# Two-layer trunk with pooling, attention and gated convolutional feed-forward layers

A Trainium2 kernel in Tile, and a series of changes to it. Each change is traced through the code, then its result is given.

The kernel turns every projection into a list of units, most with a weight quad loaded on the sync queue, split into high and low float32r parts and multiplied on the tensor engine; a post drains the banks after a group's last unit. `later` postpones vector, scalar, DMA and attention matmul work by a number of units, so that normalisation, convolution and attention run beside the weight stream. Ordinary groups accumulate in up to four of the eight `ps` banks; token-major groups use `t0` and `t1`, and with `seven` also `s2` and `s3` for a seven-product scheme over sums of activation quarters. Activations live in tagged pools with few slots (`xc` 7, `h` 5, `vt` 1), so the place of a call in the unit list decides when a slot passes on. Data dependences are tracked by Tile, and the kernel runs under `tc.manual_schedule()`.

## The inputs

The reference program's inputs, by name, type and shape:

~~~text
x: float32 [1, 256, 2048]
pool_w_in: float32 [1, 2048, 2048]
pool_w_grp: float32 [1, 4, 512, 512]
pool_scale: float32 [1, 2048]
pool_w_out: float32 [1, 2048, 2048]
attn_w_q: float32 [1, 2048, 2048]
attn_w_o: float32 [1, 2048, 2048]
shared_w_k: float32 [2048, 2048]
shared_w_v: float32 [2048, 2048]
ffn_w_up: float32 [2, 2048, 11008]
ffn_conv_w: float32 [2, 3, 11008]
ffn_conv_b: float32 [2, 11008]
ffn_w_down: float32 [2, 5504, 2048]
ln1_g: float32 [2, 2048]
ln1_b: float32 [2, 2048]
ln2_g: float32 [2, 2048]
ln2_b: float32 [2, 2048]
~~~

## The kernel

This version passes the check below. Parts that the changes do not touch are left out, as marked.

~~~python
import math
from contextlib import ExitStack
import concourse.bass as bass
import concourse.tile as tile
from concourse import mybir
from concourse._compat import with_exitstack
from concourse.masks import make_identity
F32 = mybir.dt.float32
F32R = mybir.dt.float32r
I32 = mybir.dt.int32
AF = mybir.ActivationFunctionType
OP = mybir.AluOpType
AX = mybir.AxisListType
D = 2048
T = 256
P = 128
NQ = 4
FF = 5504
NF = FF // P
ALPHA = 4.0 ** 0.25
EPS = 1e-5
SP_AHEAD = 3
WARM = 5
WARM2 = 2
LD_AHEAD = 5
NEG = -1e30
@with_exitstack
def trunk(ctx: ExitStack, tc: tile.TileContext, x, pool_w_in, pool_w_grp, pool_scale, pool_w_out,
# ... lines 29 to 31 left out
    V, A, PE = nc.vector, nc.scalar, nc.tensor
    ctx.enter_context(tc.manual_schedule())
    const = ctx.enter_context(tc.tile_pool(name="const", bufs=1))
    rawp = ctx.enter_context(tc.tile_pool(name="rawp", bufs=3))
    wp = ctx.enter_context(tc.tile_pool(name="wp", bufs=SP_AHEAD + 1))
    xcp = ctx.enter_context(tc.tile_pool(name="xcp", bufs=7))
    hp = ctx.enter_context(tc.tile_pool(name="hp", bufs=5))
    lnp = ctx.enter_context(tc.tile_pool(name="lnp", bufs=1))
    psp = ctx.enter_context(tc.tile_pool(name="psp", bufs=8, space=bass.MemoryType.PSUM))
    def bank(nm):
        return psp.tile([P, 512], F32, name=nm, tag="ps")
# ... lines 43 to 46 left out
    def pieces(i, nk):
        return [slice(k, k + 1) for k in range(nk)] if i < 4 else [slice(0, nk)]
    def do_load(i, part=None):
        src = units[i][0]
        if src is None:
            return
        nk, n = src.shape[0] // P, src.shape[1]
        if not part:
            raw[i] = rawp.tile([P, nk, n], F32, name=f"raw{i}", tag="raw")
        rows = src.rearrange("(k p) n -> p k n", p=P)
        ks = pieces(i, nk)
        for s in ks if part is None else ks[1:] if part else ks[:1]:
            nc.sync.dma_start(raw[i][:, s], rows[:, s])
    def do_split(i):
# ... lines 61 to 64 left out
        wh[i] = wp.tile(shape, F32R, name=f"wh{i}", tag="wh")
        wl[i] = wp.tile(shape, F32R, name=f"wl{i}", tag="wl")
# ... lines 67 to 72 left out
    def split_sums(i, kind):
        h = wh[i] = wp.tile([P, 4, 512], F32R, name=f"wh{i}", tag="wh")
        l = wl[i] = wp.tile([P, 4, 512], F32R, name=f"wl{i}", tag="wl")
# ... lines 76 to 92 left out
    def ahead(i):
        while state["loaded"] < min(len(units), i + LD_AHEAD + 1):
            do_load(state["loaded"])
            state["loaded"] += 1
        n = max(0, min(i - 1, SP_AHEAD) if i > 2 else 0)
        while state["split"] < min(len(units), i + n + 1):
            do_split(state["split"])
            state["split"] += 1
    def later(n, fn):
        if n == 0:
            fn()
        else:
            pending.append([n, fn])
# ... lines 106 to 123 left out
    XW = T + 2
# ... lines 125 to 150 left out
    def group(w, r0s, c0, ncol, xqs, post, mode="ab", mids=(), shifted=False):
        ps = []
        for j, (r0, nr) in enumerate(r0s):
            last = j == len(r0s) - 1
            units.append((w[r0:r0 + nr, c0:c0 + ncol],
                          mm_quad(xqs[j], ps, j == 0, last, mode, mids[j] if j < len(mids) else None, shifted),
                          (lambda: post(ps)) if last else None))
    def group_tm(w, r0s, c0, ncol, xqs, post, apart=False, seven=(), early=None):
        ps, held = [], []
        def leave():
            early(*ps[2:4])
        def opened():
            ps.extend([bank("t0"), bank("t1")])
            if seven:
                ps.extend([bank("s2"), bank("s3")])
        opening, closing = (min(seven), max(seven)) if seven else (None, None)
        def mk_seven(kind, j):
# ... lines 168 to 172 left out
                def a(k, t):
                    return lambda hl, kk: x[:, k + kk, hl, t * P:t * P + P]
                def sm(i):
                    return lambda hl, kk: sums[i][hl][:, kk, :]
# ... lines 177 to 189 left out
            return go
        def go_t(h, l, q, t, j, to=None, c=slice(0, 512)):
            nk = h.shape[1]
            s = slice(t * P, t * P + P)
            to = ps[t] if to is None else to
            for k in range(nk):
                xh, xl = q[:, k, 0, s], q[:, k, 1, s]
                PE.matmul(to, xh, h[:, k, c], start=j == 0 and k == 0, stop=False)
                PE.matmul(to, xh, l[:, k, c], start=False, stop=False)
                PE.matmul(to, xl, h[:, k, c], start=False, stop=j == len(r0s) - 1 and k == nk - 1)
# ... lines 200 to 219 left out
        def done():
            if not apart:
                post(0, ps[0])
                if len(seven) < len(r0s):
                    post(1, ps[1])
                else:
                    post(1, ps[1], 0)
                for y, z in ST.pop("onto", ()):
                    nc.gpsimd.dma_start(y, z, accum_op=OP.add)
# ... lines 229 to 236 left out
    def quad_tile(nm):
        return xcp.tile([P, 4, 2, XW], F32R, name=nm, tag="xc")
    def lo_part(dst, src, n):
        V.tensor_tensor(dst[:, 0:n, 1, :T], src, dst[:, 0:n, 0, :T].bitcast(F32), OP.subtract)
    def split_act(dst, src):
        n = src.shape[1]
        A.copy(dst[:, 0:n, 0, :T], src)
        lo_part(dst, src, n)
    rows4 = [(512 * j, 512) for j in range(4)]
    pools = {}
    H, XC, XP, ST = {}, {}, {}, {}
    vec, cvec, gbx = [], [], {}
    ident = const.tile([P, P], F32, name="ident")
    onesd = const.tile([P, P], F32, name="onesd")
    neg1 = const.tile([P, P], F32R, name="neg1")
    ones4 = const.tile([P, P], F32R, name="ones4")
    epst = const.tile([P, 1], F32, name="epst")
    inv = const.tile([P, 1, 16], F32, name="inv")
    cnt = const.tile([P, 3, P], F32, name="cnt")
    negm = const.tile([P, 3, P], F32, name="negm")
    xsrcs = [lambda j=j: XC[j] for j in range(4)]
    psrcs = [lambda j=j: XP[j] for j in range(4)]
    def resid_last(c, first, lay, which, after):
        def post(ps):
            for m in range(4):
# ... lines 262 to 282 left out
    def square(q, m):
        if m == 0:
            ST["sq"] = lnp.tile([P, 4, T], F32, name="sq", tag="sq")
        A.activation(ST["sq"][:, m:m + 2], H[q][:, m:m + 2], AF.Square)
    def fold(src, acc, nm, dt=F32):
        t2 = lnp.tile([P, 2, T], F32, name="fold2", tag="fold2")
        V.tensor_tensor(t2, src[:, 0:2, :], src[:, 2:4, :], OP.add)
        t1 = lnp.tile([P, T], dt, name=nm, tag=nm if acc is None and dt == F32 else "f1")
        V.tensor_tensor(t1, t2[:, 0, :], t2[:, 1, :], OP.add)
        if acc is None:
            return t1
        V.tensor_tensor(acc, acc, t1, OP.add)
        return acc
    def folds(q):
        ST["S"] = fold(H[q], ST["S"], "S")
        ST["Q"] = fold(ST["sq"], ST["Q"], "Q")
    def stats(q):
        square(q, 0)
        square(q, 2)
        folds(q)
    def shift(s, first, lay, which):
        ps = bank("shift")
        PE.matmul(ps[:, :T], ones4, s, start=True, stop=True)
        cs = lnp.tile([P, T], F32R, name="cs", tag="cs")
# ... lines 307 to 310 left out
        def one():
            V.tensor_tensor(H[0], H[0], cb, OP.subtract)
            if first:
                pre(1)
            stats(0)
        def two():
            xp(0, lay, which)
            if first:
                pre(2)
                pre(3)
        def pre(q):
            V.scalar_tensor_tensor(H[q], H[q], ALPHA, cb, op0=OP.mult, op1=OP.subtract)
        later(1, one)
        later(2, two)
    def xp(q, lay, which):
        g0 = 32 * which
        XP[q] = t = quad_tile("xp")
        for m in range(4):
            g = vec[lay][:, g0 + 4 * q + m:g0 + 4 * q + m + 1]
            A.activation(t[:, m, 0, :T], H[q][:, m, :], AF.Copy, scale=g)
            V.scalar_tensor_tensor(t[:, m, 1, :T], H[q][:, m, :], g, t[:, m, 0, :T].bitcast(F32),
                                   op0=OP.mult, op1=OP.subtract)
        A.copy(t[:, :, :, T:], gbx[lay, which][:, 4 * q:4 * q + 4].bitcast(F32))
    def chain(ps, lay, which, after):
        PE.matmul(ps[:, :T], onesd, ST["S"], start=True, stop=True)
        PE.matmul(ps[:, T:], onesd, ST["Q"], start=True, stop=True)
        rm = lnp.tile([P, 4, T], F32, name="rm", tag="sq")
# ... lines 338 to 346 left out
        def norm(q):
            V.tensor_tensor(H[q], H[q], rb, OP.mult)
            V.tensor_tensor(H[q], H[q], mb, OP.subtract)
        def affine(q):
            XC[q] = quad_tile("xc")
            for m in range(4):
                j = 4 * q + m
                A.activation(H[q][:, m, :], H[q][:, m, :], AF.Identity,
                             scale=vec[lay][:, g0 + j:g0 + j + 1], bias=vec[lay][:, g0 + 16 + j:g0 + 17 + j])
            A.copy(XC[q][:, :, 0, :T], H[q])
        def lo(q):
            lo_part(XC[q], H[q], 4)
            if after is not None:
                later((8, 11, 14, 17)[q], lambda: after(q))
        norm(0)
# ... lines 362 to 368 left out
    def norm_evac(ps, nb, dst):
        wgb = lnp.tile([P, 4, 2], F32, name="wgb", tag="wgb", bufs=2)
        for m in range(nb):
            A.copy(wgb[:, m, :], ps[m][:, T:XW])
        for m0 in range(0, nb, 2):
            ts = [(m, dst(m)) for m in range(m0, min(nb, m0 + 2))]
            for m, t in ts:
                V.tensor_tensor(t, ps[m][:, :T], ST["rs"], OP.mult)
            for m, t in ts:
                V.scalar_tensor_tensor(t, ST["mr"], wgb[:, m, 0:1], t, op0=OP.mult, op1=OP.subtract)
                A.activation(t, t, AF.Identity, scale=-1.0, bias=wgb[:, m, 1:2])
    def turns(mark, n, nb):
        a, b = units[mark:mark + n], units[mark + n:mark + n + nb]
        units[mark:mark + n + nb] = a[:n - 1] + b[:1] + a[n - 1:] + b[1:]
    def add_last(w, rows, srcs, first, lay, which, after=None):
        for c in range(4):
            group(w, rows, 512 * c, 512, srcs, resid_last(c, first, lay, which, after),
                  mode="a" if c == 3 else "ab", shifted=c > 0 and not first)
    PADW = 16
    pooled_q, mixed_q = {}, {}
    def pool_post(g):
        def post(ps):
            pp = pools["pool"]
            w = 2 << g
            p = pools["pb"][g % 2]
            for m in range(4):
                A.copy(p[:, m, PADW:], ps[m][:, :T])
                if g < 3:
                    V.tensor_tensor(p[:, m, PADW:], p[:, m, PADW:], ps[m][:, T:], OP.add)
            cur, lo, sh = p, 0, 1
            while sh < w:
                nxt = pp.tile([P, 4, PADW + T], F32, name="sw", tag="sw", bufs=2)
                V.tensor_tensor(nxt[:, :, lo + sh:], cur[:, :, lo + sh:], cur[:, :, lo:PADW + T - sh], OP.add)
                cur, lo, sh = nxt, lo + sh, 2 * sh
            po = pp.tile([P, 4, PADW + T], F32, name="po", tag="sw", bufs=2)[:, :, :T]
            n = w - 1
            e = pp.tile([P, 4, 16], F32, name="edge", tag="edge", bufs=2)
# ... lines 406 to 409 left out
            def two():
                pooled_q[g] = quad_tile("pooled")
                split_act(pooled_q[g], po)
            later(1, two)
        return post
    def grp_post(g):
        def post(ps):
            mixed_q[g] = t = quad_tile("mixed")
            for m in range(4):
                sc = vec[0][:, 64 + 4 * g + m:65 + 4 * g + m]
                A.activation(t[:, m, 0, :T], ps[m][:, :T], AF.Copy, scale=sc)
                V.scalar_tensor_tensor(t[:, m, 1, :T], ps[m][:, :T], sc, t[:, m, 0, :T].bitcast(F32),
                                       op0=OP.mult, op1=OP.subtract)
        return post
    XIN = {}
    def x_quad(q, halves=(0, 1)):
        xin = XIN
        if halves[0] == 0:
            H[q] = hp.tile([P, 4, T], F32, name="h", tag="h")
            XC[q] = quad_tile("xc")
        for half in halves:
            ps = bank("xT")
            for kk in range(2):
                for t in range(2):
                    k = 2 * half + kk
                    PE.transpose(ps[:, kk * T + t * P:kk * T + t * P + P], xin[q, t][:, k * P:(k + 1) * P], ident)
            pv2 = ps.rearrange("p (k t) -> p k t", k=2)
            s = slice(2 * half, 2 * half + 2)
            A.copy(XC[q][:, s, 0, :T], pv2)
            V.tensor_tensor(XC[q][:, s, 1, :T], pv2, XC[q][:, s, 0, :T].bitcast(F32), OP.subtract)
            before.setdefault(min(q + 1, 3), []).append(lambda s=s, pv2=pv2: A.copy(H[q][:, s, :], pv2))
    def add_in(g, mids=()):
        group(pool_w_in[0], rows4, 512 * g, 512, xsrcs, pool_post(g), mode="a" if g == 3 else "ab", mids=mids)
    def add_grp(g):
        group(pool_w_grp[0, g], [(0, 512)], 0, 512, [lambda: pooled_q[g]], grp_post(g), mode="a")
# ... lines 445 to 451 left out
    add_grp(1)
    mark = len(units)
    add_last(pool_w_out[0], [(512 * j, 512) for j in (3, 2, 1, 0)], [lambda j=j: mixed_q[j] for j in (3, 2, 1, 0)],
             True, 0, 0, after=lambda q: to_tokens(q))
    outs = units[mark:]
    del units[mark:]
    units.extend(outs[:2])
    add_grp(0)
    units.extend([outs[2], outs[4], outs[3]] + outs[5:])
    marks.append(len(units))
    def ffn(lay):
        w_up, w_dn = ffn_w_up[lay], ffn_w_down[lay]
        gq, gates, xs = {}, {}, {}
        chunks = [(0, 3), (3, 6), (6, 8), (8, 11)]
        every = (0, 1, 2, 3)
        sevens = {q: every for q in range(8)}
        sevens[0] = sevens[3] = (2, 3)
        sets = {0: "C", 1: "A", 2: "B", 3: "C", 4: "A", 5: "B", 6: "A", 7: "CB"[lay], 9: "A"}
        if lay == 1:
            sevens[9] = (0, 2)
        else:
            sevens[7] = (0, 1)
        free, done, own_at = {}, {}, {}
        def pads():
            u = pools["ffn"].tile([P, 4, 2 + T], F32, name="u", tag="t4")
            V.memset(u[:, :, 0:2], 0.0)
            return u
        def evac(ps, nb, mode):
            u = pads()
            if mode == "x":
                norm_evac(ps, nb, lambda m: u[:, m, 2:])
                return u
            for m in range(nb):
                A.copy(u[:, m, 2:], ps[m][:, T:])
                V.tensor_tensor(u[:, m, 2:], u[:, m, 2:], ps[m][:, :T], OP.add)
            return u
        def conv(u, blk0, nb, then, quick=False):
            cv = cvec[lay]
            c = pools["ffn"].tile([P, 4, T], F32, name="c", tag="t4")
            for m in range(nb):
                j = blk0 + m
                A.activation(c[:, m, :], u[:, m, 2:], AF.Identity, scale=cv[:, 2, j:j + 1], bias=cv[:, 3, j:j + 1])
            def tap(i, to):
                for m in range(nb):
                    j = blk0 + m
                    A.activation(to[:, m, :], u[:, m, i:i + T], AF.Copy, scale=cv[:, i, j:j + 1])
                V.tensor_tensor(c[:, :nb], c[:, :nb], to[:, :nb], OP.add)
            def second():
                tap(1, pools["ffn"].tile([P, 4, T], F32, name="a", tag="t4"))
            def third():
                tap(0, u[:, :, 0:T])
                then(c)
            for n, fn in ((1, second), (2, third)):
                later(0 if quick else n, fn)
        def gate_post(q, nb, mode):
            def post(ps):
                later(2 if mode == "x" else 0, lambda: gate_chain(q, nb, mode, ps))
            return post
        def gate_chain(q, nb, mode, ps):
                u = evac(ps, nb, mode)
                def gated(c):
                    def three():
                        A.activation(c[:, :nb], c[:, :nb], AF.Silu)
                        gates[q] = c
                    later(1, three)
                later(1, lambda: conv(u, 4 * q, nb, gated))
        def left_sums(q, s):
            where = sets[q]
            fp = pools["ffn"]
            pool, tag = {"A": (lnp, "sq"), "B": (hp, "h"), "C": (fp, "xsc")}[where]
            two = pool.tile([P, 2, 2, 2, P], F32R, name="xs01", tag=tag, bufs=1 if where == "C" else None)
            def apart():
                return [lnp.tile([P, 2, P], F32R, name=f"xs3{nm}", tag=nm) for nm in ("S", "Q")]
            if where == "B":
                one = apart()
            else:
                one = fp.tile([P, 2, 2, P], F32R, name="xs2", tag="xs" if where == "A" else "xsd", bufs=1)
                one = [one[:, 0], one[:, 1]]
            if len(sevens[q]) < 4 and q not in own_at:
                own = apart()
            else:
                own = [gq[q][:, 0:2, hl, P:T] for hl in range(2)]
            xs[q] = [[two[:, i, hl] for hl in range(2)] for i in range(2)] + [one, own]
            a11, a12, a21, a22 = (s[:, k:k + 2, t * P:t * P + P] for k, t in ((0, 0), (2, 0), (0, 1), (2, 1)))
            f = pools["ffn"].tile([P, 4, 2 + T], F32, name="f", tag="t4")[:, :, :T]
            d = [f[:, i].rearrange("p (k t) -> p k t", k=2) for i in range(4)]
            V.tensor_tensor(d[0], a21, a22, OP.add)
            V.tensor_tensor(d[1], d[0], a11, OP.subtract)
            V.tensor_tensor(d[2], a21, a11, OP.subtract)
            if q not in own_at:
                V.tensor_tensor(d[3], a12, d[1], OP.subtract)
            def rest():
                both = f[:, 0:2].rearrange("p s (k t) -> p s k t", k=2)
                halve([((two[:, :, 0], two[:, :, 1]), both), (one, d[2])] + [(own, d[3])] * (q not in own_at))
            def halve(vs):
                for v, src in vs:
                    A.copy(v[0], src)
                for v, src in vs:
                    V.tensor_tensor(v[1], src, v[0].bitcast(F32), OP.subtract)
            def last():
                f = pools["ffn"].tile([P, 4, 2 + T], F32, name="f", tag="t4")[:, :, :T]
                d = [f[:, i].rearrange("p (k t) -> p k t", k=2) for i in range(2)]
                for hl in range(2):
                    V.tensor_tensor(d[hl], gq[q][:, 2:4, hl, :P].bitcast(F32), two[:, 1, hl].bitcast(F32), OP.subtract)
                V.tensor_tensor(d[0], d[0], d[1], OP.add)
                halve([(own, d[0])])
            later(1, rest)
            if q in own_at:
                at(own_at[q], last)
        def val_post(q, nb, mode):
            def post(ps):
                later(1 if q == 0 else 0, lambda: val_chain(q, nb, mode, ps))
            return post
        def val_chain(q, nb, mode, ps):
            u = evac(ps, nb, mode)
            def valued(c):
                s = gates.pop(q)
                V.tensor_tensor(s[:, :nb], s[:, :nb], c[:, :nb], OP.mult)
                def three():
                    gq[q] = quad_tile("g")
                    split_act(gq[q], s[:, :nb])
                    if q in sevens:
                        left_sums(q, s)
                at(free.get(q, 0), three)
            after(done.get(q, 0) or state["done"] + (0 if q in (2, 5) or (q == 10 and lay == 0) else 1), lambda: conv(u, NF + 4 * q, nb, valued, q == 10))
        def after(u, fn):
            later(max(u - state["done"], 0), fn)
        def at(u, fn):
            later(max(u - state["done"], 1), fn)
        def up(q):
            nb = min(4, NF - 4 * q)
            x0 = q == 0
            mode = "x" if x0 else "ab"
            mark = len(units)
            group(w_up, rows4, 512 * q, nb * P, psrcs if x0 else xsrcs, gate_post(q, nb, mode),
                  mode=mode)
            group(w_up, rows4, FF + 512 * q, nb * P, xsrcs, val_post(q, nb, "ab"))
            us = units[mark:]
            del units[mark:]
            return us[:4], us[4:]
        def weave(us, ks):
            items = []
            for k in ks:
                if len(k) > 3 and k[3] == "b":
                    items[-1].append(k)
                else:
                    items.append([k])
            ends = []
            def put(item):
                units.extend(item)
                ends.append(len(units) - 1)
            for i, u in enumerate(us):
                if len(items) == 2 and i % 2 == 0:
                    put(items[i // 2])
                units.append(u)
                if len(items) > 2 and i > 0:
                    put(items[i - 1])
            return ends
        def down(n, last):
            qs = (7, 6) if n == 2 and lay == 0 else range(*chunks[n])
            rows = [(512 * q, min(512, FF - 512 * q)) for q in qs]
            srcs = [lambda q=q: gq[q] for q in qs]
            groups = []
            mark = len(units)
            for c in range(4):
                sv = {j: (lambda q=q: xs[q]) for j, q in enumerate(qs) if c in sevens.get(q, ())}
                group_tm(w_dn, rows, 512 * c, 512, srcs, tm_post(lay, n, c), apart=last and c == 3,
                         seven=sv, early=early_post(c, not last))
                groups.append(units[mark:])
                del units[mark:]
            return groups
        for q in range(3):
            for us in up(q):
                units.extend(us)
        for n in (0, 1):
# ... lines 627 to 629 left out
            free[q] = done[q + 1] = ends[3][-1]
            own_at[chunks[n][0]] = ends[1][0]
            if n == 0:
                for us in up(q + 2):
                    units.extend(us)
        d = down(2, False)
        for us, ks in zip(up(8) + up(9) + up(10), [()] + d + [()]):
            units.extend(us)
            units.extend(ks)
        free[9] = len(units) - 5
        mark = len(units)
        if lay == 0:
# ... lines 642 to 649 left out
    HT = {}
    def to_tokens(q):
        if q == 0:
            ST["hb"] = hp.tile([P, 4, T], F32, name="hb", tag="h")
        hb = ST["hb"]
        hf = hb.rearrange("p m t -> p (m t)")
        V.transpose(hf.rearrange("p (t m c) -> p m t c", t=2, m=4), H[q].rearrange("p m (t c) -> p m t c", t=2))
        def to():
            HT[q] = hp.tile([P, 4, T], F32, name="ht", tag="h").rearrange("p a t -> p (a t)").rearrange(
                "p (t c) -> p t c", t=2)
            return HT[q].rearrange("p t c -> p (t c)")
        moves(hf, to)
    def moves(fr, to):
        fr = fr.rearrange("p (k b j) -> p b k j", k=8, b=4)
        dst = []
        def part(i, n):
            if i == 0:
                dst.append(to().rearrange("p (k a j) -> p a k j", k=8, a=4))
            for ab in range(i, i + n):
                a, b = ab // 4, ab % 4
                nc.sync.dma_start(dst[0][32 * b:32 * b + 32, a], fr[32 * a:32 * a + 32, b])
        for k, (i, n) in enumerate(((0, 6), (6, 5), (11, 5))):
            later(k + 1, lambda i=i, n=n: part(i, n))
    def to_features(c):
        hb = hp.tile([P, 4, T], F32, name="hb", tag="h")
        hf = hb.rearrange("p m t -> p (m t)")
        V.transpose(hf.rearrange("p (m t c) -> p t m c", m=4, t=2), HT[c].rearrange("p t (m c) -> p t m c", m=4))
        def to():
            H[c] = hp.tile([P, 4, T], F32, name="h", tag="h")
            return H[c].rearrange("p m t -> p (m t)")
        moves(hf, to)
    def early_post(c, by_dma):
        def post(p16, p75):
            w = lnp.tile([P, 512], F32, name="w", tag="fold2")
            u = lnp.tile([P, 256], F32, name="u3", tag="f1")
# ... lines 685 to 689 left out
            if by_dma:
                u5 = lnp.tile([P, 256], F32, name="u5", tag="cs")
# ... lines 692 to 701 left out
    def tm_post(lay, n, c):
        parts = [slice(0, 256), slice(256, 512)]
        first, last = n == 0, n == 3
        def post(t, ps, half=None):
            y = HT[c][:, t, :]
            if lay == 0 and n == 2 and t == 1:
                later(3, lambda: to_features(c))
            if half is None and first:
# ... lines 710 to 715 left out
            else:
                V.tensor_tensor(y[:, parts[half]], y[:, parts[half]], ps[:, :256], OP.add)
            if not last:
                return
            if c == 0 and t == 0:
                ST["bn"] = lnp.tile([P, 2, 8, 6], F32, name="bn", tag="cs")
            for i in range(2) if half is None else (half,):
                V.bn_stats(ST["bn"][:, t, 2 * c + i, :], y[:, parts[i]])
            if c == 2 and t == 1:
                for nm, w in (("g", ln2_g), ("b", ln2_b)):
                    r = rawp.tile([P, 4, 512], F32, name=nm, tag="raw")
                    nc.sync.dma_start(r.rearrange("p a c -> p (a c)"), w[1:2, :].to_broadcast([P, D]))
                    ST[nm] = r
                later(2, early)
            if c == 3 and t == 0:
                finish0()
            if c == 3 and half == 1:
                finish1()
        def store(by, cc, t, c=slice(0, 512)):
            by.dma_start(out[0, t * P:(t + 1) * P, 512 * cc:512 * cc + 512][:, c], HT[cc][:, t, c])
        def early():
            for t in range(2):
                for cc in range(3):
                    z = HT[cc][:, t, :]
                    V.tensor_tensor(z, z, ST["g"][:, cc, :], OP.mult)
        def finish0():
            mv = lnp.tile([P, 6], F32, name="mv", tag="mv", bufs=2)
# ... lines 743 to 749 left out
            w = lnp.tile([P, 2, 512], F32, name="w", tag="sq")
            for cc in range(2):
                A.activation(z[cc], z[cc], AF.Copy, scale=mv[:, 3:4])
                V.scalar_tensor_tensor(w[:, cc, :], g[cc], mv[:, 4:5], b[cc], op0=OP.mult, op1=OP.add)
                nc.gpsimd.dma_start(z[cc], w[:, cc, :], accum_op=OP.add)
            V.scalar_tensor_tensor(z[3], z[3], mv[:, 3:4], b[3], op0=OP.mult, op1=OP.add)
            store(nc.sync, 3, 0)
            t = lnp.tile([P, 512], F32, name="w2", tag="fold2")
            V.scalar_tensor_tensor(t, g[2], mv[:, 4:5], b[2], op0=OP.mult, op1=OP.add)
            V.scalar_tensor_tensor(z[2], z[2], mv[:, 3:4], t, op0=OP.mult, op1=OP.add)
            for cc in (2, 0, 1):
                store(nc.sync, cc, 0)
        def finish1():
            mv = lnp.tile([P, 6], F32, name="mv", tag="mv", bufs=2)
            V.bn_aggr(mv[:, 0:2], ST["bn"][:, 1])
            z = [HT[cc][:, 1, :] for cc in range(4)]
            g, b = [ST["g"][:, cc, :] for cc in range(4)], [ST["b"][:, cc, :] for cc in range(4)]
            ps = [bank("gb") for cc in range(3)]
            for cc in range(3):
                PE.matmul(ps[cc], ident, b[cc], start=True, stop=False)
            A.activation(mv[:, 2:3], mv[:, 1:2], AF.Sqrt, bias=epst)
            V.reciprocal(mv[:, 3:4], mv[:, 2:3])
            V.scalar_tensor_tensor(mv[:, 4:5], mv[:, 0:1], -1.0, mv[:, 3:4], op0=OP.mult, op1=OP.mult)
            dg = lnp.tile([P, P], F32, name="dg", tag="f1")
            V.tensor_scalar(dg, ident, mv[:, 4:5], None, op0=OP.mult)
            for cc in range(3):
                PE.matmul(ps[cc], dg, g[cc], start=False, stop=True)
            V.scalar_tensor_tensor(z[3], z[3], mv[:, 0:1], g[3], op0=OP.subtract, op1=OP.mult)
            V.scalar_tensor_tensor(z[3], z[3], mv[:, 3:4], b[3], op0=OP.mult, op1=OP.add)
            store(nc.scalar, 3, 1)
            for cc in range(2):
                V.scalar_tensor_tensor(z[cc], z[cc], mv[:, 3:4], ps[cc], op0=OP.mult, op1=OP.add)
                store((nc.sync, nc.scalar)[cc], cc, 1)
            for by, c in zip((nc.sync, nc.scalar), parts):
                V.scalar_tensor_tensor(z[2][:, c], z[2][:, c], mv[:, 3:4], ps[2][:, c], op0=OP.mult, op1=OP.add)
                store(by, 2, 1, c)
        return post
    ffn(0)
    marks.append(len(units))
    scale = 1.0 / math.sqrt(P)
    qk, pr, oq, pT, vts = {}, {}, {}, {}, {}
    def v_tile(c):
        if c not in vts:
            vts[c] = pools["attn"].tile([P, 2, 512], F32, name="vt", tag="vt")
        return vts[c][:, 0, :], vts[c][:, 1, :]
    def v_post(c):
        def post(t, ps):
            v = v_tile(c)[t]
            if c > 0:
                V.tensor_tensor(v, v, ps, OP.add)
            elif t == 0:
                A.copy(v, ps)
            else:
                V.tensor_copy(v, ps)
        return post
    def v_early(c):
        def early(p16, p75):
            v0, v1 = v_tile(c)
            left, right = v0[:, :256], v0[:, 256:]
            A.copy(left, p16[:, :256])
            V.tensor_tensor(right, left, p16[:, 256:], OP.add)
            V.tensor_tensor(v1[:, :256], right, p75[:, :256], OP.add)
            V.tensor_tensor(right, right, p75[:, 256:], OP.add)
            V.tensor_tensor(v1[:, 256:], v1[:, :256], p75[:, 256:], OP.add)
        return early
    vsums = {}
    def v_sums(q, then):
        ap = pools["attn"]
        x = H[q]
        a11, a12, a21, a22 = (x[:, k:k + 2, t * P:t * P + P] for k, t in ((0, 0), (2, 0), (0, 1), (2, 1)))
        f = ap.tile([P, 4, T], F32, name="f", tag="k")
        d = [f[:, i].rearrange("p (k t) -> p k t", k=2) for i in range(4)]
        V.tensor_tensor(d[0], a21, a22, OP.add)
        V.tensor_tensor(d[1], d[0], a11, OP.subtract)
        V.tensor_tensor(d[2], a21, a11, OP.subtract)
        V.tensor_tensor(d[3], a12, d[1], OP.subtract)
        def rest():
            if q < 3:
                t = quad_tile("xsum")
                vsums[q] = [[t[:, i, hl, :T].rearrange("p (k t) -> p k t", k=2) for hl in range(2)] for i in range(4)]
                split_act(t, f)
                then()
                return
            w = lnp.tile([P, 2, T], F32R, name="vs0", tag="fold2")
            z = ap.tile([P, 2, T], F32R, name="vs3", tag="vs3")
            vs = [[w[:, 0], w[:, 1]], [z[:, 0], z[:, 1]]]
            for pair in (("S", "Q"), ("cs", "f1")):
                vs.append([lnp.tile([P, T], F32R, name=f"vs{nm}", tag=nm) for nm in pair])
            for i, v in enumerate(vs):
                A.copy(v[0], f[:, i])
            for i, v in enumerate(vs):
                V.tensor_tensor(v[1], f[:, i], v[0].bitcast(F32), OP.subtract)
            vsums[q] = [[u.rearrange("p (k t) -> p k t", k=2) for u in v] for v in vs]
            then()
        later(1, rest)
    def qk_post(nm, hq):
        def post(ps):
            later(2 if hq == 0 and nm == "k" else 0, lambda: evac(ps))
        def evac(ps):
            ap = pools["attn"]
            o = ap.tile([P, 4, T], F32, name=nm, tag=nm)
            qk[nm] = o
            if hq == 0 and nm == "k":
                norm_evac(ps, 4, lambda m: o[:, m, :])
            else:
                for m in range(4):
                    A.copy(o[:, m, :], ps[m][:, T:])
                    V.tensor_tensor(o[:, m, :], o[:, m, :], ps[m][:, :T], OP.add)
            if nm == "q":
                s0, b0, b1, o0, o1 = ((2, 4, 7, 8, 11), (2, 4, 7, 12, 14), (9, 11, 14, 15, 18), (2, 3, 5, 7, 8))[hq]
                later(s0, lambda: scores(hq, range(0, 2)))
                later(b0, lambda: blocks(hq, (0, 1)))
                later(s0 + 1, lambda: scores(hq, range(2, 4)))
                later(b1, lambda: blocks(hq, (2, 3)))
                later(o0, lambda: outputs(hq, (0, 1)))
                later(o1, lambda: outputs(hq, (2, 3)))
                if hq == 0:
                    later(4, lambda: v_sums(3, lambda: v_sums(1, lambda: v_sums(2, lambda: None))))
        return post
    def scores(hq, ms):
        ap = pools["attn"]
        for m in ms:
            ps = bank("s")
            q, k = qk["q"][:, m, :], qk["k"][:, m, :]
            PE.matmul(ps[:, 0:P], q[:, :P], k[:, :P], start=True, stop=True)
            PE.matmul(ps[:, P:3 * P], q[:, P:], k, start=True, stop=True)
            if m % 2 == 0:
                two = ap.tile([P, 2, 3, P], F32, name="p", tag="p", bufs=2)
            s = two[:, m % 2]
            sf, nf, cf = (t.rearrange("p a b -> p (a b)") for t in (s, negm, cnt))
            V.scalar_tensor_tensor(sf, ps[:, :3 * P], scale, nf, op0=OP.mult, op1=OP.add)
            mx = ap.tile([P, 6], F32, name="mx", tag="mx", bufs=4)
            parts = ((0, slice(0, P)), (1, slice(P, 3 * P)))
            for t, sl in parts:
                V.tensor_reduce(mx[:, t:t + 1], sf[:, sl], AX.X, OP.max)
            V.tensor_scalar(mx[:, 2:4], mx[:, 0:2], -1.0, None, op0=OP.mult)
            for t, sl in parts:
                A.activation(sf[:, sl], sf[:, sl], AF.Exp, bias=mx[:, 2 + t:3 + t])
            pr[hq, m] = (s, mx, two)
        for m in ms:
            s, mx, _ = pr[hq, m]
            sf, cf = (t.rearrange("p a b -> p (a b)") for t in (s, cnt))
            for t, sl in parts:
                V.scalar_tensor_tensor(sf[:, sl], sf[:, sl], 1.0, cf[:, sl], op0=OP.mult, op1=OP.mult,
                                       accum_out=mx[:, 4 + t:5 + t])
            V.reciprocal(mx[:, 0:2], mx[:, 4:6])
            for t, sl in parts:
                V.tensor_scalar(sf[:, sl], sf[:, sl], mx[:, t:t + 1], None, op0=OP.mult)
    def blocks(hq, ms):
        two = pr.pop((hq, ms[0]))[2]
        pr.pop((hq, ms[1]))
        b = hp.tile([P, 6 * P], F32, name="pb", tag="h")
        V.transpose(b, two.rearrange("p h s k -> p (h s k)"))
        pool, tag = (pools["attn"], "pT") if ms[0] == 0 else (lnp, "sq")
        t = pool.tile([P, 2, 3 * P], F32, name="pTs", tag=tag)
        for m in ms:
            pT[hq, m] = t[:, m % 2]
        to = t.rearrange("p h s -> p (h s)").rearrange("p (k a j) -> p a k j", k=6, a=4)
        fr = b.rearrange("p (k b j) -> p b k j", k=6, b=4)
        def move():
            for i in range(4):
                for j in range(4):
                    by = nc.sync if i < 2 else nc.gpsimd
                    by.dma_start(to[32 * j:32 * j + 32, i], fr[32 * i:32 * i + 32, j])
        later(1, move)
    def outputs(hq, ms):
        if ms[0] == 0:
            oq[hq] = quad_tile("o")
        vt = vts[hq]
        for m in ms:
            hd = slice(m * P, (m + 1) * P)
            ps = bank("o")
            t = pT.pop((hq, m))
            PE.matmul(ps[:, :T], vt[:, 0, hd], t[:, :T], start=True, stop=False)
            PE.matmul(ps[:, P:T], vt[:, 1, hd], t[:, T:], start=False, stop=True)
            A.copy(oq[hq][:, m, 0, :T], ps[:, :T])
            V.tensor_tensor(oq[hq][:, m, 1, :T], ps[:, :T], oq[hq][:, m, 0, :T].bitcast(F32), OP.subtract)
    def v_group(hq):
        js = (0, 1, 2, 3)
        seven = {0: (), 1: (1, 2, 3), 2: (1, 2, 3), 3: (3,)}[hq]
        group_tm(shared_w_v, rows4, 512 * hq, 512, xsrcs, v_post(hq),
                 seven={j: (lambda j=j: vsums[j]) for j in js if j in seven}, early=v_early(hq))
    for hq in range(4):
        x0 = hq == 0
        group(shared_w_k, rows4, 512 * hq, 512, psrcs if x0 else xsrcs, qk_post("k", hq), mode="x" if x0 else "ab")
        if hq == 1:
            v_group(hq)
        group(attn_w_q[0], rows4, 512 * hq, 512, xsrcs, qk_post("q", hq))
        if hq != 1:
            v_group(hq)
    add_last(attn_w_o[0], rows4, [lambda j=j: oq[j] for j in range(4)], True, 1, 0, after=to_tokens)
    marks.append(len(units))
    ffn(1)
    marks.append(len(units))
    with tc.tile_pool(name="start", bufs=1) as stp:
        one1 = stp.tile([P, P], F32, name="one1")
        for q in range(NQ):
            for t in range(2):
                XIN[q, t] = stp.tile([P, 512], F32, name=f"xin{q}{t}")
            halves = [slice(0, 256), slice(256, 512)] if q == 0 else [slice(0, 512)]
            for i, h in enumerate(halves):
                for t in range(2):
                    nc.sync.dma_start(XIN[q, t][:, h], x[0, t * P:(t + 1) * P, 512 * q:512 * q + 512][:, h])
                if q == 0:
                    do_load(0, i)
# ... lines 955 to 958 left out
            if q == 0:
                make_identity(nc, ident)
                V.memset(one1, 1.0)
                warm = bank("warm")
                for i in range(WARM):
                    PE.matmul(warm[:, :P], one1, one1, start=True, stop=True)
        V.memset(onesd, 1.0 / D)
        V.memset(neg1.bitcast(F32), 0.0)
# ... lines 967 to 969 left out
        for c in range(16):
            nc.gpsimd.memset(inv[:, :, c:c + 1], 1.0 / (c + 1))
        x_quad(0, (0,))
        warm = bank("warm")
        for i in range(WARM2):
            PE.matmul(warm[:, :P], one1, one1, start=True, stop=True)
        run_units(3)
    with tc.tile_pool(name="pool", bufs=1) as pp:
        pools["pool"] = pp
        pools["pb"] = [pp.tile([P, 4, PADW + T], F32, name=f"pb{i}") for i in range(2)]
        for b in pools["pb"]:
            V.memset(b[:, :, :PADW], 0.0)
        vrow, crow = [], []
        for l in range(2):
            n = 80 if l == 0 else 64
            r = pp.tile([80, P], F32, name=f"vrow{l}")
            for j, w in enumerate((ln1_g, ln1_b, ln2_g, ln2_b)):
                nc.gpsimd.dma_start(r[16 * j:16 * j + 16], w[l].rearrange("(k p) -> k p", p=P))
            if l == 0:
                nc.gpsimd.dma_start(r[64:80], pool_scale[0].rearrange("(k p) -> k p", p=P))
            vrow.append((r, n))
            cr = pp.tile([2 * NF, 4, P], F32, name=f"crow{l}")
            nc.gpsimd.dma_start(cr[:, 0:3, :], ffn_conv_w[l].rearrange("j (k p) -> k j p", p=P))
            nc.gpsimd.dma_start(cr[:, 3, :], ffn_conv_b[l].rearrange("(k p) -> k p", p=P))
            crow.append(cr)
        def late_consts(l):
            r, n = vrow[l]
            ps = bank("vT")
            PE.transpose(ps[:, :n], r[:n], ident[:n, :n])
            t = const.tile([P, 80], F32, name=f"vec{l}")
            A.copy(t[:, :n], ps[:, :n])
            vec.append(t)
            for which in ((0, 1) if l == 0 else (0,)):
                gx = const.tile([P, 16, 2, 2], F32R, name=f"gb{l}{which}")
                gb = t[:, 32 * which:32 * which + 32].rearrange("p (s k) -> p k s", s=2)
                A.copy(gx[:, :, 0, :], gb)
                V.tensor_tensor(gx[:, :, 1, :], gb, gx[:, :, 0, :].bitcast(F32), OP.subtract)
                gbx[l, which] = gx
            ps = bank("cT")
            for j in range(4):
                PE.transpose(ps[:, 128 * j:128 * j + 2 * NF], crow[l][:, j, :], ident[:2 * NF, :2 * NF])
            t = const.tile([P, 4, 2 * NF], F32, name=f"cv{l}")
            A.copy(t, ps.rearrange("p (j c) -> p j c", j=4)[:, :, :2 * NF])
            cvec.append(t)
        def masks(i):
            both = lnp.tile([P, 4, T], F32, name="dist", tag="sq")
            dist, fm = (both[:, j, :P] for j in range(2))
            two = lnp.tile([P, 2, T], I32, name="idist", tag="fold2")
            idist, im = two[:, 0, :P], two[:, 1, :P]
            nc.gpsimd.iota(dist, pattern=[[-1, P]], base=P * (i == 1), channel_multiplier=1,
                           allow_small_or_imprecise_dtypes=True)
            cn = cnt[:, i, :]
# ... lines 1022 to 1029 left out
            if i == 0:
                for t in (cnt, negm):
                    A.copy(t[:, 2, :], t[:, 0, :])
        for i in range(2):
            later(9 + i, lambda i=i: masks(i))
# ... lines 1035 to 1037 left out
    with tc.tile_pool(name="ffn0", bufs=4) as fp:
        pools["ffn"] = fp
        run_units(marks[1])
    with tc.tile_pool(name="attn", bufs=1) as ap:
        pools["attn"] = ap
        run_units(marks[2])
    with tc.tile_pool(name="ffn1", bufs=4) as fp:
        pools["ffn"] = fp
        run_units(marks[3])
_INS = ["x", "pool_w_in", "pool_w_grp", "pool_scale", "pool_w_out", "attn_w_q", "attn_w_o", "shared_w_k",
        "shared_w_v", "ffn_w_up", "ffn_conv_w", "ffn_conv_b", "ffn_w_down", "ln1_g", "ln1_b", "ln2_g", "ln2_b"]
_OUTS = [((1, 256, 2048), "float32")]
def kernel(**inputs):
# ... lines 1051 to 1057 left out
    for name in _INS:
        a = _np.ascontiguousarray(inputs[name])
        arrays[f"in_{name}_dram"] = a
        args.append(nc.dram_tensor(f"in_{name}_dram", a.shape, _mybir.dt.from_np(a.dtype), kind="ExternalInput").ap())
    for i, (shape, dtype) in enumerate(_OUTS):
        dt = _mybir.dt.from_np(_np.dtype(dtype))
        args.append(nc.dram_tensor(f"out_{i}_dram", shape, dt, kind="ExternalOutput").ap())
# ... lines 1065 to 1070 left out
~~~

## The check

Each version is built for the chip and then run in the instruction-level simulator with its race detector on. The run must end, and the outputs must be finite and agree with the reference within bounds. A version can fail by a data race (a PSUM bank conflict among them), a semaphore race, a deadlock, NaN or inf, wrong values, a read of memory that it has not written, or a refusal by the build. The simulator fills memory that was never written with NaN and refuses most reads of bytes that still belong to an earlier tile. Tile gives a tile its slot at its first write; tiles of one tag take their slots in the order in which the code first writes them, while other ready work may be reordered; a deadlock over slots is found when the kernel is built.

## Change 1, to the kernel above

~~~diff
--- before.py
+++ after.py
@@ -470,7 +470,7 @@
         if lay == 1:
             sevens[9] = (0, 2)
         else:
-            sevens[7] = (0, 1)
+            del sevens[7]
         free, done, own_at = {}, {}, {}
         def pads():
             u = pools["ffn"].tile([P, 4, 2 + T], F32, name="u", tag="t4")
~~~

In the first layer's `ffn`, the change removes block 7 from `sevens`, so its down-projection uses ordinary products for all four column groups and `left_sums` no longer runs for it. Two things are to be checked: whether `down(2, ...)` with only block 6 in `seven` still opens, accumulates and closes every bank, and whether `gq[7]` stays intact until `go_t` has read it for every column group.

In the first layer `down(2, False)` runs over `qs = (7, 6)`, so block 7 is `j = 0` and block 6 is `j = 1`. `sv` keeps a block where `c in sevens.get(q, ())`. Without key 7 this gives one entry, block 6, for each of the four `c`; `xs[7]`, which nothing fills now, is never looked up. `opened` takes `t0`, `t1`, `s2` and `s3`, four of eight banks. `go_t` on block 7 sets `start=j == 0 and k == 0` on `t0` and `t1`, block 6 closes as the last row, and `done` finds one entry against two rows and drains `ps[1]` whole. `sevens[7] = (0, 1)` already gave column groups 2 and 3 this shape, so every column group opens and closes a form the kernel already builds.

`val_chain` writes `gq[7]` in `split_act` and then tests `if q in sevens`. The test is false for 7, so neither `rest` nor `halve` touches the tile. Its only later accessors are the `go_t` matmuls, and its `xc` slot is released after the last of them, so all four column groups read what `split_act` wrote.

Verdict: it passes the check.

Result: the version passed the check.

## Change 2, to the kernel above

~~~diff
--- before.py
+++ after.py
@@ -801,6 +801,11 @@
                 A.copy(v, ps)
             else:
                 V.tensor_copy(v, ps)
+            if t == 1 and c == 3:
+                later(1, lambda: transposes(c, (0, 1)))
+                later(2, lambda: transposes(c, (2, 3)))
+                later(2, lambda: outputs(c, (0, 1)))
+                later(3, lambda: outputs(c, (2, 3)))
         return post
     def v_early(c):
         def early(p16, p75):
@@ -856,13 +861,13 @@
                     A.copy(o[:, m, :], ps[m][:, T:])
                     V.tensor_tensor(o[:, m, :], o[:, m, :], ps[m][:, :T], OP.add)
             if nm == "q":
-                s0, b0, b1, o0, o1 = ((2, 4, 7, 8, 11), (2, 4, 7, 12, 14), (9, 11, 14, 15, 18), (2, 3, 5, 7, 8))[hq]
-                later(s0, lambda: scores(hq, range(0, 2)))
-                later(b0, lambda: blocks(hq, (0, 1)))
-                later(s0 + 1, lambda: scores(hq, range(2, 4)))
-                later(b1, lambda: blocks(hq, (2, 3)))
-                later(o0, lambda: outputs(hq, (0, 1)))
-                later(o1, lambda: outputs(hq, (2, 3)))
+                later(2, lambda: scores(hq, range(0, 2)))
+                later(3, lambda: scores(hq, range(2, 4)))
+                if hq < 3:
+                    later(4, lambda: blocks(hq, (0, 1)))
+                    later(7, lambda: blocks(hq, (2, 3)))
+                    later(8 if hq == 1 else 8, lambda: outputs(hq, (0, 1)))
+                    later(14 if hq == 1 else 11, lambda: outputs(hq, (2, 3)))
                 if hq == 0:
                     later(4, lambda: v_sums(3, lambda: v_sums(1, lambda: v_sums(2, lambda: None))))
         return post
@@ -895,23 +900,34 @@
             V.reciprocal(mx[:, 0:2], mx[:, 4:6])
             for t, sl in parts:
                 V.tensor_scalar(sf[:, sl], sf[:, sl], mx[:, t:t + 1], None, op0=OP.mult)
+    def turned(hq, ms):
+        pool, tag = (pools["attn"], "pT") if ms[0] == 0 else (lnp, "sq")
+        t = pool.tile([P, 2, 3 * P], F32, name="pTs", tag=tag)
+        for m in ms:
+            pT[hq, m] = t[:, m % 2]
+        return t
+    def transposes(hq, ms):
+        t = turned(hq, ms)
+        for m in ms:
+            ps = bank("pT")
+            s = pr.pop((hq, m))[0]
+            for i in range(3):
+                PE.transpose(ps[:, i * P:(i + 1) * P], s[:, i, :], ident)
+            A.copy(t[:, m % 2], ps[:, :3 * P])
     def blocks(hq, ms):
         two = pr.pop((hq, ms[0]))[2]
         pr.pop((hq, ms[1]))
         b = hp.tile([P, 6 * P], F32, name="pb", tag="h")
         V.transpose(b, two.rearrange("p h s k -> p (h s k)"))
-        pool, tag = (pools["attn"], "pT") if ms[0] == 0 else (lnp, "sq")
-        t = pool.tile([P, 2, 3 * P], F32, name="pTs", tag=tag)
-        for m in ms:
-            pT[hq, m] = t[:, m % 2]
+        t = turned(hq, ms)
         to = t.rearrange("p h s -> p (h s)").rearrange("p (k a j) -> p a k j", k=6, a=4)
         fr = b.rearrange("p (k b j) -> p b k j", k=6, b=4)
-        def move():
-            for i in range(4):
+        def move(rows):
+            for i in rows:
                 for j in range(4):
-                    by = nc.sync if i < 2 else nc.gpsimd
-                    by.dma_start(to[32 * j:32 * j + 32, i], fr[32 * i:32 * i + 32, j])
-        later(1, move)
+                    nc.sync.dma_start(to[32 * j:32 * j + 32, i], fr[32 * i:32 * i + 32, j])
+        later(1, lambda: move((0, 1)))
+        later(2, lambda: move((2, 3)))
     def outputs(hq, ms):
         if ms[0] == 0:
             oq[hq] = quad_tile("o")
@@ -932,10 +948,10 @@
     for hq in range(4):
         x0 = hq == 0
         group(shared_w_k, rows4, 512 * hq, 512, psrcs if x0 else xsrcs, qk_post("k", hq), mode="x" if x0 else "ab")
-        if hq == 1:
+        if hq in (1, 2):
             v_group(hq)
         group(attn_w_q[0], rows4, 512 * hq, 512, xsrcs, qk_post("q", hq))
-        if hq != 1:
+        if hq in (0, 3):
             v_group(hq)
     add_last(attn_w_o[0], rows4, [lambda j=j: oq[j] for j in range(4)], True, 1, 0, after=to_tokens)
     marks.append(len(units))
~~~

The change transposes the last head group's probabilities on the tensor engine, puts `v_group(2)` before its query group, and sets the second group's `outputs` delays to 8 and 14. Two things are to be checked: whether `oq[3]` is complete before `add_last` reads it, and whether the one `vt` slot can pass from `vts[1]` to `vts[2]` with `outputs(1, (2, 3))` at that delay.

`v_post(3)` queues `outputs(c, (0, 1))` at 2 and `outputs(c, (2, 3))` at 3 when the last value group ends. `add_last` then walks `rows4`, one unit per quad, so `oq[3]` is first read in its fourth unit. The second call falls on the third unit, and the tile's reads depend on its writes, so `oq[3]` is complete.

For the `vt` slot, 4 key units follow the second query group, then `v_group(2)`. Its quads 1 to 3 are pairs of units: 1 + 6 = 7 units, ending at the 11th. `outputs(1, (0, 1))` at 8 is ahead of that end. `outputs(1, (2, 3))` at 14 falls on the third unit of the next query group.

There `v_group(2)` holds `t0`, `t1`, `s2`, `s3` and the query group 4 banks: 8 of 8. The former wait for `vts[2]`, which waits for the one `vt` slot; `vts[1]` keeps it until heads 2 and 3 multiply; their matmuls wait for a bank; the query group's remaining matmuls are queued behind them. No step can move.

Verdict: it deadlocks.

Result: the version deadlocked.

~~~text
DeadlockException: Deadlock detected!
Tile vt_10889 (needed by I-10890, InstTensorCopy from kernel.py::814) is waiting for a slot of tag 'vt' (without tag= or offset=, a tile's tag is its name) of pool 'attn' (bufs=1); all of that tag's slots are held by vt_10229.
Tile o_11015 (needed by I-11016, InstMatmult from kernel.py::939) is waiting for a slot of tag 'ps' of pool 'psp' (bufs=8); all of that tag's slots are held by acc_10903, acc_10904, acc_10905, acc_10906, s2_10648, s3_10649, t0_10646, t1_10647.
Tile raw238_10939 (needed by I-10940, InstDMACopy from kernel.py::59) is waiting for a slot of tag 'raw' of pool 'rawp' (bufs=3); all of that tag's slots are held by raw235_10835, raw236_10859, raw237_10897.
If the tiles on a line above must be live at the same time, raise bufs= for their tag or give some of them another tag.
[cut]
~~~

## Change 3, on top of change 1

~~~diff
--- before.py
+++ after.py
@@ -527,7 +527,7 @@
             else:
                 one = fp.tile([P, 2, 2, P], F32R, name="xs2", tag="xs" if where == "A" else "xsd", bufs=1)
                 one = [one[:, 0], one[:, 1]]
-            if len(sevens[q]) < 4 and q not in own_at:
+            if q == 9:
                 own = apart()
             else:
                 own = [gq[q][:, 0:2, hl, P:T] for hl in range(2)]
@@ -801,6 +801,11 @@
                 A.copy(v, ps)
             else:
                 V.tensor_copy(v, ps)
+            if t == 1 and c == 3:
+                later(1, lambda: transposes(c, (0, 1)))
+                later(2, lambda: transposes(c, (2, 3)))
+                later(2, lambda: outputs(c, (0, 1)))
+                later(3, lambda: outputs(c, (2, 3)))
         return post
     def v_early(c):
         def early(p16, p75):
@@ -856,13 +861,13 @@
                     A.copy(o[:, m, :], ps[m][:, T:])
                     V.tensor_tensor(o[:, m, :], o[:, m, :], ps[m][:, :T], OP.add)
             if nm == "q":
-                s0, b0, b1, o0, o1 = ((2, 4, 7, 8, 11), (2, 4, 7, 12, 14), (9, 11, 14, 15, 18), (2, 3, 5, 7, 8))[hq]
-                later(s0, lambda: scores(hq, range(0, 2)))
-                later(b0, lambda: blocks(hq, (0, 1)))
-                later(s0 + 1, lambda: scores(hq, range(2, 4)))
-                later(b1, lambda: blocks(hq, (2, 3)))
-                later(o0, lambda: outputs(hq, (0, 1)))
-                later(o1, lambda: outputs(hq, (2, 3)))
+                later(2, lambda: scores(hq, range(0, 2)))
+                later(3, lambda: scores(hq, range(2, 4)))
+                if hq < 3:
+                    later(4, lambda: blocks(hq, (0, 1)))
+                    later(7, lambda: blocks(hq, (2, 3)))
+                    later(8, lambda: outputs(hq, (0, 1)))
+                    later(11, lambda: outputs(hq, (2, 3)))
                 if hq == 0:
                     later(4, lambda: v_sums(3, lambda: v_sums(1, lambda: v_sums(2, lambda: None))))
         return post
@@ -895,23 +900,34 @@
             V.reciprocal(mx[:, 0:2], mx[:, 4:6])
             for t, sl in parts:
                 V.tensor_scalar(sf[:, sl], sf[:, sl], mx[:, t:t + 1], None, op0=OP.mult)
+    def turned(hq, ms):
+        pool, tag = (pools["attn"], "pT") if ms[0] == 0 else (lnp, "sq")
+        t = pool.tile([P, 2, 3 * P], F32, name="pTs", tag=tag)
+        for m in ms:
+            pT[hq, m] = t[:, m % 2]
+        return t
+    def transposes(hq, ms):
+        t = turned(hq, ms)
+        for m in ms:
+            ps = bank("pT")
+            s = pr.pop((hq, m))[0]
+            for i in range(3):
+                PE.transpose(ps[:, i * P:(i + 1) * P], s[:, i, :], ident)
+            A.copy(t[:, m % 2], ps[:, :3 * P])
     def blocks(hq, ms):
         two = pr.pop((hq, ms[0]))[2]
         pr.pop((hq, ms[1]))
         b = hp.tile([P, 6 * P], F32, name="pb", tag="h")
         V.transpose(b, two.rearrange("p h s k -> p (h s k)"))
-        pool, tag = (pools["attn"], "pT") if ms[0] == 0 else (lnp, "sq")
-        t = pool.tile([P, 2, 3 * P], F32, name="pTs", tag=tag)
-        for m in ms:
-            pT[hq, m] = t[:, m % 2]
+        t = turned(hq, ms)
         to = t.rearrange("p h s -> p (h s)").rearrange("p (k a j) -> p a k j", k=6, a=4)
         fr = b.rearrange("p (k b j) -> p b k j", k=6, b=4)
-        def move():
-            for i in range(4):
+        def move(rows):
+            for i in rows:
                 for j in range(4):
-                    by = nc.sync if i < 2 else nc.gpsimd
-                    by.dma_start(to[32 * j:32 * j + 32, i], fr[32 * i:32 * i + 32, j])
-        later(1, move)
+                    nc.sync.dma_start(to[32 * j:32 * j + 32, i], fr[32 * i:32 * i + 32, j])
+        later(1, lambda: move((0, 1)))
+        later(2, lambda: move((2, 3)))
     def outputs(hq, ms):
         if ms[0] == 0:
             oq[hq] = quad_tile("o")
@@ -932,10 +948,10 @@
     for hq in range(4):
         x0 = hq == 0
         group(shared_w_k, rows4, 512 * hq, 512, psrcs if x0 else xsrcs, qk_post("k", hq), mode="x" if x0 else "ab")
-        if hq == 1:
+        if hq in (1, 2):
             v_group(hq)
         group(attn_w_q[0], rows4, 512 * hq, 512, xsrcs, qk_post("q", hq))
-        if hq != 1:
+        if hq in (0, 3):
             v_group(hq)
     add_last(attn_w_o[0], rows4, [lambda j=j: oq[j] for j in range(4)], True, 1, 0, after=to_tokens)
     marks.append(len(units))
~~~

The change gives only block 9 a separate `own`, turns the last head group's probabilities with `PE.transpose`, moves `v_group(2)` ahead of its query group and retimes `outputs`. Two things are to be checked: whether every block whose `own` lies in `gq[q]` has no later ordinary read of that region, and whether `outputs(1, ...)` can release `vts[1]` without depending on work behind `v_early(2)`.

`sevens` sends blocks 0 to 6 to `left_sums` in the first layer, 0 to 7 and 9 in the second. Blocks 1, 2, 4, 5, 6 and the second layer's 7 are in `seven` for all four column groups, so no ordinary read of their `gq[q]` exists. Blocks 0 and 3 have `(2, 3)`; `own_at` puts their `last` at `ends[1][0]`, the end of their item in column group 1, the last ordinary one. Block 9, with `(0, 2)`, gets `apart()`.

After the second query group come 4 key units and `v_group(2)`: one unit plus three pairs, ending at the 11th. `outputs(1, (0, 1))` at 8 needs an `xc` slot for `oq[1]`. Four `XC`, `oq[0]` and two `xsum` fill all 7, but `vsums[1]` is last read in the 7th unit.

`outputs(1, (2, 3))` at 11 precedes the query group's banks, opened at the 12th. `v_group(2)` holds 4 of 8, so two heads find banks and multiply. Those reads free `vts[1]` without waiting on `vts[2]`.

Verdict: it passes the check.

Result: the version passed the check.

## Change 4, on top of change 3

~~~diff
--- before.py
+++ after.py
@@ -470,7 +470,7 @@
         if lay == 1:
             sevens[9] = (0, 2)
         else:
-            del sevens[7]
+            sevens[7] = (0, 1)
         free, done, own_at = {}, {}, {}
         def pads():
             u = pools["ffn"].tile([P, 4, 2 + T], F32, name="u", tag="t4")
@@ -527,7 +527,7 @@
             else:
                 one = fp.tile([P, 2, 2, P], F32R, name="xs2", tag="xs" if where == "A" else "xsd", bufs=1)
                 one = [one[:, 0], one[:, 1]]
-            if q == 9:
+            if len(sevens[q]) < 4 and q not in own_at:
                 own = apart()
             else:
                 own = [gq[q][:, 0:2, hl, P:T] for hl in range(2)]
@@ -866,8 +866,8 @@
                 if hq < 3:
                     later(4, lambda: blocks(hq, (0, 1)))
                     later(7, lambda: blocks(hq, (2, 3)))
-                    later(8, lambda: outputs(hq, (0, 1)))
-                    later(11, lambda: outputs(hq, (2, 3)))
+                    later(12 if hq == 1 else 8, lambda: outputs(hq, (0, 1)))
+                    later(14 if hq == 1 else 11, lambda: outputs(hq, (2, 3)))
                 if hq == 0:
                     later(4, lambda: v_sums(3, lambda: v_sums(1, lambda: v_sums(2, lambda: None))))
         return post
~~~

The change restores block 7 to the first layer's `sevens` for two column groups, restores the earlier `own` condition, and sets the second head group's `outputs` delays to 12 and 14. Two things are to be checked: whether block 7's `own` is kept apart from the `gq[7]` data that `go_t` reads, and whether `outputs(1, ...)` can release the `vt` slot that `vts[2]` needs without a circular wait.

`sevens[7] = (0, 1)` has length 2, and `own_at` receives only the keys 0 and 3, the first blocks of chunks `(0, 3)` and `(3, 6)`. The condition is true for block 7, so `own = apart()` lies in the `S` and `Q` slots of `lnp`. `rest` writes there, and `go_t` in column groups 2 and 3 reads a `gq[7]` that only `split_act` wrote. This place holds.

After the second query group come 4 key units and the 7 units of `v_group(2)`: one, plus a pair for each quad in `(1, 2, 3)`. The next query group takes units 12 to 15. Delays 12 and 14 put `outputs(1, ...)` on its first and third.

`v_group(2)` holds `t0`, `t1`, `s2`, `s3`, the query group 4 more: 8 of 8 `ps` slots. `A.copy(left, p16[:, :256])` must write `vts[2]` before the first four drain, and needs the one `vt` slot. `vts[1]` holds it until `outputs(1, ...)` multiplies, which needs a bank. The query group's remaining matmuls queue behind, so its banks stay full. Everything waits.

Verdict: it deadlocks.

Result: the version deadlocked.

~~~text
DeadlockException: Deadlock detected!
Tile o_10929 (needed by I-10930, InstMatmult from kernel.py::939) is waiting for a slot of tag 'ps' of pool 'psp' (bufs=8); all of that tag's slots are held by acc_10892, acc_10893, acc_10894, acc_10895, s2_10648, s3_10649, t0_10646, t1_10647.
Tile vt_10878 (needed by I-10879, InstTensorCopy from kernel.py::814) is waiting for a slot of tag 'vt' (without tag= or offset=, a tile's tag is its name) of pool 'attn' (bufs=1); all of that tag's slots are held by vt_10229.
Tile raw238_10939 (needed by I-10940, InstDMACopy from kernel.py::59) is waiting for a slot of tag 'raw' of pool 'rawp' (bufs=3); all of that tag's slots are held by raw235_10824, raw236_10848, raw237_10886.
If the tiles on a line above must be live at the same time, raise bufs= for their tag or give some of them another tag.
[cut]
~~~
